# A change to a kernel

A Trainium2 kernel in Tile. Each change is traced through the code before it is run; then its result is given, and at the end why.

## The inputs

From the reference program:

~~~python
D_MODEL = 1024
BATCH = 1
SEQ = 256
DEPTH = 2
CTX_LEN = 256
GRID_W = 64
NORM_EPS = 1e-6
GDN_HEADS = 8
GDN_HEAD_DIM = 128
GDN_WIDTH = GDN_HEADS * GDN_HEAD_DIM
GDN_CHUNK = 64
QKV_CONV = 5
CMLP_GROUPS = 4
CMLP_CHUNK = 128
CMLP_WIDTH = 512
CMLP_GROUP_DIM = CMLP_WIDTH // CMLP_GROUPS
POOL_WINDOWS = (2, 4, 8, 16)
POOL_GROUPS = 4
POOL_WIDTH = 512
POOL_GROUP_DIM = POOL_WIDTH // POOL_GROUPS
N_BRANCH = 3
IN_SIZES = (GDN_WIDTH, GDN_WIDTH, GDN_WIDTH, GDN_WIDTH, 2 * GDN_HEADS, 2 * GDN_HEADS,
            CMLP_WIDTH, CMLP_WIDTH, POOL_WIDTH, N_BRANCH * D_MODEL)
IN_COLS = sum(IN_SIZES)
N_EXPERTS = 16
EXPERT_FF = 1024
EC_CAPACITY = 2
kernel_name = 'hybrid_gdn_cmlp_pool_ecmoe_dit'
~~~

The reference program's inputs, by name, type and shape:

~~~text
x: float32 [1, 256, 1024]
c: float32 [1, 1024]
ctx: float32 [1, 256, 1024]
c_ctx: float32 [1024]
w_ada: float32 [2, 1024, 6144]
b_ada: float32 [2, 6144]
norm1_w: float32 [2, 1024]
norm2_w: float32 [2, 1024]
w_in: float32 [2, 1024, 8736]
qkv_conv_w: float32 [2, 5, 3072]
gdn_a_log: float32 [2, 2, 8]
gdn_dt_bias: float32 [2, 2, 8]
gdn_norm_w: float32 [2, 128]
cmlp_ln_w: float32 [2, 512]
cmlp_ln_b: float32 [2, 512]
cmlp_w_s: float32 [2, 4, 128, 128]
cmlp_b_s: float32 [2, 4, 128]
pool_w: float32 [2, 4, 128, 128]
pool_scale: float32 [2, 512]
w_br_a: float32 [2, 1024, 1024]
w_br_b: float32 [2, 512, 1024]
w_br_c: float32 [2, 512, 1024]
w_out: float32 [2, 1024, 1024]
w_router: float32 [2, 1024, 16]
w_gate: float32 [2, 16, 1024, 1024]
w_up: float32 [2, 16, 1024, 1024]
w_down: float32 [2, 16, 1024, 1024]
final_norm_w: float32 [1024]
~~~

## The kernel

This version passes the check below. Parts that the changes do not touch are left out, as marked.

~~~python
import numpy as np
import concourse.bass as bass
from concourse import mybir
F32 = mybir.dt.float32
F32R = mybir.dt.float32r
U32 = mybir.dt.uint32
I32 = mybir.dt.int32
AF = mybir.ActivationFunctionType
ALU = mybir.AluOpType
AX = mybir.AxisListType
PSUM = bass.MemoryType.PSUM
DRAM = bass.MemoryType.DRAM
D = 1024
EPS = 1e-6
NH = 8
WINDOWS = (2, 4, 8, 16)
NE = 16
CAP = 32
BIG = 1e30
COL_Q, COL_K, COL_V, COL_Z = 0, 1024, 2048, 3072
COL_AB = 4096
COL_U, COL_VG, COL_P = 4128, 4640, 5152
COL_G = 5664
LEVELS = (1, 2, 4, 8, 16)
C_ID, C_ONE, C_CUM, C_NB, C_NM, C_IC, C_PX, C_IOTA, C_PCOL = 0, 128, 256, 512, 768, 1088, 1120, 1632, 1888
C_LEN = 1890
# ... lines 27 to 51 left out
        same = (r // (2 * b)) == (q // (2 * b))
# ... lines 53 to 90 left out
PAGE = 2048
PAGES = 25
UNIT = 32
class Tl:
    def __init__(s, prog, shape, dt, space, name, lim):
        s.prog, s.shape, s.dt, s.space, s.name, s.lim = prog, list(shape), dt, space, name, lim
        n = 1
        for d in shape[1:]:
            n *= d
        s.n = n
        s.size = -(-n // UNIT) * UNIT
        s.addr, s.alive, s.left, s.first, s.last = None, False, 0, None, None
        s.writes, s.reads, s.pe = [], [], None
# ... lines 104 to 119 left out
class Page:
    def __init__(s, i, dt, cls=None):
        s.i, s.dt, s.cls, s.tile = i, dt, cls, None
    def real(s, prog):
        if s.tile is None:
            s.tile = prog.pool.tile([128, PAGE], s.dt, tag=f"page{s.i}", bufs=1, name=f"page{s.i}")
        return s.tile
class View:
    def __init__(s, tile, chain=()):
        s.tile, s.chain = tile, chain
    def __getitem__(s, i):
        return View(s.tile, s.chain + ((0, i),))
    def rearrange(s, pat, /, **kw):
        return View(s.tile, s.chain + ((1, pat, kw),))
    def bitcast(s, dt):
        return View(s.tile, s.chain + ((2, dt),))
    def to_broadcast(s, sh):
        return View(s.tile, s.chain + ((3, sh),))
    def rows(s, off, dims):
        return View(s.tile, s.chain + ((4, off, dims),))
    def ap(s, addr):
# ... lines 141 to 153 left out
    def real(s):
        return s.ap(s.tile.addr)
# ... lines 156 to 158 left out
    def __init__(s, prog, eng):
        s.prog, s.eng = prog, eng
    def __getattr__(s, fn):
        return lambda *a, **k: s.prog.record(s.eng, fn, a, k)
# ... lines 163 to 179 left out
class Prog:
    def __init__(s, nc, pool, banks, limits):
        s.nc, s.pool, s.banks = nc, pool, banks
        s.probe = Page(0, F32).real(s)
        s.ops, s.bias, s.gate, s.win, s.limits = [], 0, 0, limits["window"], limits
        s.tensor, s.vector, s.scalar, s.gpsimd = (Eng(s, (e,)) for e in ("pe", "dve", "act", "pool"))
        s.sync = Eng(s, ("dma",))
        s.ad = Eng(s, ("act", "dve"))
        s.any = Eng(s, ("act", "dve", "pool"))
        s.av, s.vg = Eng(s, ("act", "dve")), Eng(s, ("dve", "pool"))
    def tile(s, shape, dt=F32, name="", lim=None):
        return View(Tl(s, shape, dt, "sbuf", name, lim))
    def bank(s, name="", lim="ps"):
        return View(Tl(s, [128, 512], F32, "psum", name, lim))
    def dram(s, ap, name=""):
        t = Tl(s, list(ap.shape), F32, "dram", name, None)
        t.addr = ap
        return View(t)
# ... lines 198 to 201 left out
        op.succ, op.tiles, op.deps = [], {}, set()
# ... lines 203 to 252 left out
        def free(ap):
            n = 1
            for d in tuple(ap.shape)[1:]:
                n *= d
            return n
        def views():
            for v in list(op.a) + list(op.k.values()):
                if not isinstance(v, View) and hasattr(v, "shape") and hasattr(v, "ap"):
                    yield v
# ... lines 262 to 281 left out
        rate = 1.92 if wide == 2 and not psum and op.fn in ("copy", "tensor_copy", "tensor_scalar", "scale") else 0.96
# ... lines 283 to 285 left out
    def order(s):
# ... lines 287 to 289 left out
        N = len(ops)
# ... lines 291 to 298 left out
        use = lambda t: ([("ps", 1)] if t.space == "psum" else [("sb", t.size)]) + (
            [(t.lim, 1)] if t.lim in s.limits else [])
        tiles = []
# ... lines 302 to 376 left out
        def release(t):
            t.alive = False
            for r, z in use(t):
                prof[r][front[0]:t.last + 1] -= z
            give(t, t.addr)
# ... lines 382 to 392 left out
        same = {"pe": 0.0, "act": 155.0, "dve": 130.0, "pool": 105.0, "dma": 1000.0}
# ... lines 394 to 398 left out
        def backlog(o, x):
            return sum(ops[y[1]].cost[o] for y in ready[o] if y < x and len(ops[y[1]].eng) == 1 and not started[y[1]])
# ... lines 401 to 405 left out
        while left:
# ... lines 407 to 423 left out
            for e in engines:
# ... lines 425 to 440 left out
                while queues:
# ... lines 442 to 450 left out
                    if started[op.i]:
                        continue
                    if len(op.eng) > 1 and any(
                            o != e and max(freeat[o], now) + op.cost[o] + backlog(o, x) < now + op.cost[e] for o in op.eng):
                        aside.append(x)
                        tries += 1
                        continue
                    if op.i - front[0] > op.win or front[0] < op.gate or not alloc(op):
                        aside.append(x)
                        tries += 1
# ... lines 461 to 502 left out
    def emit(s, out):
        eng = {"pe": s.nc.tensor, "act": s.nc.scalar, "dve": s.nc.vector, "pool": s.nc.gpsimd, "dma": s.nc.sync}
        r = lambda v: v.real() if isinstance(v, View) else v
        for op in out:
            a, k, fn = [r(v) for v in op.a], {n: r(v) for n, v in op.k.items()}, op.fn
            if fn == "copy":
                fn = "tensor_copy"
                if op.on == "act":
# ... lines 511 to 522 left out
XAT = 4
CALLS = (-2, -1)
EAT = 8
EARLY = 3
LATE = 600
ORDER = ((), (), (0, 1), (2, 3))
FILL = (3, 1, 1)
ROOM = dict(w=0, wa=4096)
EVERY = (0.6, 1.4)
NY = 2
WIN = (2000, 1200, 5000)
class Mix:
    def __init__(s, l, k, full):
        s.l, s.k, s.full = l, k, full
        s.off, s.qoff = 256 * k, 256 * k if l == 0 else 0
        s.ya = [None] * 4
class Net:
    def __init__(s, tc, t, out, dbg=None):
        s.tc, s.t, s.out = tc, t, out
    def act(s, out, in_, func, **kw):
        s.nc.scalar.activation(out, in_, func, **kw)
    def tt(s, out, a, b, op, eng=None):
        (eng or s.nc.vector).tensor_tensor(out, a, b, op=op)
    def mm(s, out, lhsT, rhs, start, stop, chk=True):
        s.nc.tensor.matmul(out, lhsT, rhs, start=start, stop=stop, skip_group_check=not chk)
    def bc_rows(s, ap, off, dims):
        if isinstance(ap, View):
            return ap.rows(off, dims)
        return bass.AP(tensor=ap.tensor, offset=ap.offset + off, ap=[[0, 128]] + dims)
    def mod_rows(s, l, k, c):
        return s.modd[l][c // 2].rows((64 * (c % 2) + k) * 512, [[32 * 512, 2], [1, 512]])
    def bank(s, name):
        return s.p.bank(name)
    def rsqrt(s, out, x, shape):
        V = s.nc.vector
        y = s.p.tile([128] + shape, F32, name="rq")
        p = s.p.tile([128] + shape, F32, name="rq")
        V.tensor_scalar(out.bitcast(I32), x.bitcast(I32), -0.5, float(0x5f3759df), op0=ALU.mult, op1=ALU.add)
        for _ in range(2):
            s.tt(y, out, out, ALU.mult)
            s.tt(y, y, x, ALU.mult)
            V.tensor_scalar(p, y, 0.375, -1.25, op0=ALU.mult, op1=ALU.add)
            s.tt(p, p, y, ALU.mult)
            V.scalar_tensor_tensor(out, p, 1.875, out, op0=ALU.add, op1=ALU.mult)
    def rms_scale(s, out, ss):
        v = s.p.tile([128, 2], F32, name="rm")
        s.nc.vector.tensor_scalar(v, ss, 1.0 / D, EPS, op0=ALU.mult, op1=ALU.add)
        s.rsqrt(out, v, [2])
    def run(s):
        tc, t = s.tc, s.t
        limits = dict(w=4, hi=5, wa=5, we=16, fill=0.92, window=800, spare=0, clock=4096 / 1.2, share=0.45, quad=4, room=ROOM)
        with tc.tile_pool(name="sb", bufs=1) as sb, tc.tile_pool(name="ps", bufs=1, space=PSUM) as ps, \
                tc.tile_pool(name="dram", bufs=1, space=DRAM) as dp, tc.manual_schedule():
            banks = [ps.tile([128, 512], F32, name=f"bank{i}") for i in range(8)]
            s.p = s.nc = Prog(tc.nc, sb, banks, limits)
            s.modd = [[s.p.dram(dp.tile([128, 512], F32, name=f"mod{l}{g}")) for g in range(3)] for l in range(2)]
            s.rowsd = [[s.p.dram(dp.tile([48, 256], F32, name=f"rows{l}{k}")) for k in range(2)] for l in range(2)]
            s.record()
            s.p.emit(s.p.order())
    def record(s):
        nc, t, p = s.nc, s.t, s.p
        craw = p.tile([128, 8, 2], F32, name="craw")
        nc.sync.dma_start(craw, t["cs"])
        s.cst = p.tile([128, C_LEN], F32, name="cst")
        nc.sync.dma_start(s.cst[:, 0:C_CUM], t["cst"][:, 0:C_CUM])
        c = s.cst
        s.ident = c[:, C_ID:C_ID + 128]
        s.ones = c[:, C_ONE:C_ONE + 128]
        s.cum = c[:, C_CUM:C_CUM + 256].rearrange("p (d i) -> p d i", d=2)
# ... lines 592 to 594 left out
        s.px = c[:, C_PX:C_PX + 512].rearrange("p (g i) -> p g i", g=4)
        s.iota = c[:, C_IOTA:C_IOTA + 256]
        s.pcol = c[:, C_PCOL:C_PCOL + 2]
        s.onesr = p.tile([16, 128], F32R, name="onesr")
        nc.vector.tensor_copy(s.onesr, s.ones[0:16, :])
        s.cs32 = p.tile([128, 8, 32], F32, name="cs32")
        nc.vector.memset(s.cs32, 0.0)
        cth = p.tile([128, 8, 2], F32, name="cth")
# ... lines 603 to 605 left out
        s.sel4 = p.tile([4, 4, 32], F32, name="sel4")
        nc.vector.tensor_copy(s.sel4, s.ident[0:4, 0:4, None].to_broadcast([4, 4, 32]))
        s.xs = [None, None]
        s.rows = [t["ctx"], t["x"]]
        s.xin = [p.tile([128, 2, D], F32, name="xin") for _ in range(2)]
        nc.sync.dma_start(s.xin[0], s.rows[0].rearrange("(t p) d -> p t d", p=128))
        s.small = {}
        for n, sh in (("n1", [128, 2, 8]), ("conv", [128, 2, 24, 5]), ("psc", [128, 2, 4]), ("wr", [128, 2, 8, 16]),
                      ("alog", [128, 2, 16]), ("dtb", [128, 2, 16]), ("gnw", [128, 2, 128])):
            s.small[n] = p.tile(sh, F32, name="sm_" + n)
        nc.sync.dma_start(s.small["n1"], t["n1"])
        s.A1 = p.tile([128, 2, 2, 8], F32, name="A1")
        s.B1 = p.tile([128, 2, 2, 8], F32, name="B1")
        s.later, s.calls, s.halves, s.shT, s.shw = [], 0, 0, {}, {}
        s.selA = p.tile([128, 2, 2], F32, name="selA")
        i4 = s.ident.rearrange("p (h a r) -> p h a r", h=2, a=2)
        s.tt(s.selA, i4[:, 0, :, 0:2], i4[:, 1, :, 0:2], ALU.add)
        for n, _ in enumerate(s.ada_in(0)):
            if n == EAT:
                s.mark = len(p.ops)
            if n == XAT:
                nc.sync.dma_start(s.xin[1], s.rows[1].rearrange("(t p) d -> p t d", p=128))
        p.bias = LATE
        nc.sync.dma_start(s.cst[:, C_CUM:C_LEN], t["cst"][:, C_CUM:C_LEN])
# ... lines 630 to 634 left out
        s.wr = p.tile([128, 2, 8, 32], F32, name="wr32")
# ... lines 636 to 640 left out
    def pump(s, every):
        s.calls += every
        while s.later and s.calls >= 1:
            s.calls -= 1
            win, s.p.win = s.p.win, 10 ** 9
            if next(s.later[0], None) is None:
                s.later.pop(0)
            s.p.win = win
    def flush(s):
        while s.later:
            s.pump(1)
    def layer(s, l):
# ... lines 653 to 656 left out
        s.hh = [p.tile([128, 2, 512], F32R, name="hh") for _ in range(4)]
        s.hl = [p.tile([128, 2, 512], F32R, name="hl") for _ in range(4)]
        hs = [s.norm_T(m) for m in ms]
        for m, h32 in zip(ms, hs):
            s.start(m, h32)
        s.later.append(s.ada(l, (1, 2)))
        if l == 0:
            s.later.append(s.ada_in(1))
        s.every, s.calls = EVERY[l], CALLS[l]
        s.gdn(l, ms, s.side(l, ms))
        s.flush()
# ... lines 668 to 675 left out
    def ada(s, l, groups):
        nc, t = s.nc, s.t
        for g in groups:
            ps = s.bank("ada")
            for kt in range(8):
                ws = []
                for a in range(2):
                    w = s.p.tile([128, 2, 512], F32, name="wada", lim="wa")
# ... lines 684 to 686 left out
                if kt == 0:
                    b = s.p.tile([4, 512], F32, name="bada")
# ... lines 689 to 694 left out
            mr = s.p.tile([128, 512], F32, name="mr")
            s.p.av.copy(mr, ps)
            nc.sync.dma_start(s.modd[l][g], mr)
            if g == 1:
                s.shift(l, mr)
    def shift(s, l, mr):
        nc = s.nc
        tp = s.bank("adaT")
        i4 = s.ident.rearrange("p (a h r) -> p a h r", a=2, h=2)[:, 1, :, 0:2]
        for q in range(4):
            s.mm(tp[:, 4 * q:4 * q + 4].rearrange("p (h r) -> p h r", h=2), mr[:, 128 * q:128 * q + 128], i4, True, True)
        s.shT[l] = s.p.tile([128, 2, 8], F32, name="shT")
        nc.vector.tensor_copy(s.shT[l].rearrange("p r (h q) -> p q h r", h=2), tp[:, 0:16].rearrange("p (q h r) -> p q h r", q=4, h=2))
        ps = s.bank("lgg")
        for r in range(2):
            for g in range(4):
                kt = 4 * r + g
                s.mm(ps[32 * g:32 * g + 32, 0:2], s.wr[:, l, kt, :], s.shT[l][:, :, kt], r == 0, r == 1)
        part = s.p.tile([128, 2], F32, name="shp")
        nc.vector.tensor_copy(part, ps[:, 0:2])
# ... lines 715 to 717 left out
        s.shw[l] = s.p.tile([128, 2, 16], F32, name="shw")
        nc.vector.tensor_copy(s.shw[l], out[:, 0:64].rearrange("p (r e) -> p r e", r=2)[:, :, 0:16])
    def ada_in(s, l):
        nc, t = s.nc, s.t
        for hf in range(2):
            ps = s.bank("ada")
            for kt in range(8):
                w = s.p.tile([128, 2, 512], F32, name="wada", lim="wa")
                nc.sync.dma_start(w, t["w_ada"][l, kt * 128:(kt + 1) * 128, 0:2048].rearrange("p (a f c) -> p a f c", a=2, f=2)[:, :, hf, :])
                if kt == 0:
                    b = s.p.tile([2, 512], F32, name="bada")
# ... lines 729 to 735 left out
            mr = s.p.tile([128, 512], F32, name="mr")
            s.p.av.copy(mr, ps)
            tp = s.bank("adaT")
            for q in range(4):
                s.mm(tp[:, 4 * q:4 * q + 4], mr[:, 128 * q:128 * q + 128], s.selA.rearrange("p a r -> p (a r)"), True, True)
            v = tp[:, 0:16].rearrange("p (q a r) -> p q a r", q=4, a=2)
            fs = slice(4 * hf, 4 * hf + 4)
            to = lambda a: a[:, l, :, fs].rearrange("p r q -> p q r")
            nc.vector.scalar_tensor_tensor(to(s.A1), v[:, :, 1, :], 1.0, s.small["n1"][:, l, fs, None].to_broadcast([128, 4, 2]),
                                           op0=ALU.add, op1=ALU.mult)
            nc.vector.tensor_copy(to(s.B1), v[:, :, 0, :])
    def wsplit(s, src, cols=256):
        nc = s.nc
        s.halves += 1
        early = s.halves % 2 == 1 and s.halves < 2 * EARLY
        if early:
            s.p.bias = s.mark - len(s.p.ops)
        w = s.p.tile([128, 4, cols], F32, name="w", lim="w")
        nc.sync.dma_start(w, src.rearrange("(k p) c -> p k c", p=128))
        hl = s.p.tile([128, 2, 4, cols], F32R, name="hl", lim="hi")
# ... lines 756 to 762 left out
    def block(s, x, kt):
        return x[kt] if len(x[0].tile.shape) == 2 else x[kt // 2][:, kt % 2, :]
    def proj(s, src, rng, xh=None, xl=None):
        s.pump(s.every)
        xh, xl = xh or s.hh, xl or s.hl
        n = rng.stop - rng.start
        w = [s.wsplit(src[512 * kh:512 * kh + 512, :]) for kh in range(src.shape[0] // 512)]
        units = []
        for u in range(n // 256):
            ps = s.bank("pj")
            v, bl = (ps[:, None, :], (u,)) if n == 512 else (ps.rearrange("p (b c) -> p b c", b=2), (0, 1))
            ops = [(b, 4 * kh + k, k, wt, xt) for kh, (hi, lo) in enumerate(w) for b in bl for k in range(4)
                   for wt, xt in ((hi, xh), (hi, xl), (lo, xh))]
            for z, (b, kt, k, wt, xt) in enumerate(ops):
                s.mm(v[:, b - bl[0], :], wt[:, k, 128 * b:128 * b + 128], s.block(xt, kt)[:, rng], z == 0,
                     z == len(ops) - 1, chk=False)
            units.append((v, slice(bl[0], bl[-1] + 1)))
        return units
    def proj_tok(s, src, offs, xh=None, xl=None):
        s.pump(s.every)
        xh, xl = xh or s.hh, xl or s.hl
        w = [s.wsplit(src[512 * kh:512 * kh + 512, :]) for kh in range(src.shape[0] // 512)]
        out = []
# ... lines 786 to 794 left out
    def start(s, m, h32):
        m.cl = s.p.tile([128, 2, 8, 16], F32, name="cl")
        s.decays(m.l, m.k, h32, m.cl)
    def gdn(s, l, ms, side):
        p = s.p
        Y, X = [], []
        for r in range(NY):
            Y.append(p.tile([128, 2, 2, 2, 128], F32, name="Y"))
            s.nc.gpsimd.memset(Y[r], 0.0)
            X.append(p.tile([128, 2, 2, 64], F32, name="X64"))
# ... lines 805 to 809 left out
        def keys():
            for j in range(4):
                qkv[j] = {}
                yield from s.heads_in(l, j, ms, qkv[j])
                for z in ORDER[j]:
                    zs[z] = s.heads_z(l, z, full)
                    yield 1
# ... lines 817 to 839 left out
    def norm_T(s, m):
        nc, l, k = s.nc, m.l, m.k
        x = s.xin[k] if l == 0 else s.p.tile([128, 2, D], F32, name="xin")
        ss = s.p.tile([128, 2], F32, name="ss")
        xr = x if l == 0 else s.xs[k]
        h32 = s.p.tile([128, 8, 256], F32, name="h32")
# ... lines 846 to 848 left out
        rs = s.p.tile([128, 2], F32, name="rstd")
# ... lines 850 to 865 left out
    def decays(s, l, k, h32, cl):
        nc = s.nc
        V = nc.vector
        w = s.p.tile([128, 8, 32], F32, name="wab")
# ... lines 870 to 872 left out
        T = lambda n: s.p.tile([128, 2, 16], F32, name=n)
# ... lines 874 to 888 left out
        V.tensor_scalar(den, e, 2.0, None, op0=ALU.add)
# ... lines 890 to 897 left out
        V.tensor_scalar(y, y, 0.0, None, op0=ALU.max)
        V.tensor_scalar(pl, pl, 2.0, None, op0=ALU.mult)
        s.tt(pl, pl, y, ALU.add)
        ea = s.p.tile([128, 16], F32, name="ea")
        s.act(ea, s.small["alog"][:, l, :], AF.Exp)
        V.tensor_scalar(ea, ea, -1.0, None, op0=ALU.mult)
        g = s.p.tile([128, 2, 16], F32, name="g")
# ... lines 905 to 923 left out
        rw = s.p.tile([128, 256], F32, name="rw")
        V.tensor_copy(rw[0:48, :], tp[0:48, 0:256])
        nc.sync.dma_start(s.rowsd[l][k], rw[0:48, :])
    def cols32(s, name, ws, xs):
        ps = s.bank(name + "g")
        for r in range(2):
            for g in range(4):
                s.mm(ps[32 * g:32 * g + 32, 0:256], ws[4 * r + g], xs[4 * r + g], r == 0, r == 1)
        part = s.p.tile([128, 256], F32, name=name + "p")
        s.p.av.copy(part, ps[:, 0:256])
        out = s.bank(name)
        for i in range(2):
            s.mm(out[:, 32 * i:32 * i + 32], part[:, 128 * i:128 * i + 128], s.identc, True, True)
        return out
    def conv_silu(s, l, units, blk, out):
        cw = s.small["conv"]
        eng = s.nc.vector
        for v, bs in units:
            nb, n = (bs.stop - bs.start, out.tile.shape[2])
            raw = s.p.tile([128, nb, n], F32, name="raw")
            s.act(raw, v, AF.Copy)
            for b in range(nb):
                st = lambda a: a.rearrange("p (s t) -> p s t", t=256)
                acc, c, x = s.p.tile([128, n], F32, name="acc"), cw[:, l, blk + bs.start + b, :], st(raw[:, b, :])
# ... lines 948 to 953 left out
                th = s.p.tile([128, n], F32, name="th")
                s.act(th, acc, AF.Tanh, scale=0.5)
                eng.scalar_tensor_tensor(out[:, bs.start + b, :], th, 1.0, acc, op0=ALU.add, op1=ALU.mult)
    def to_tokens(s, src, off, name):
        ps = s.bank(name).rearrange("p (t h c) -> p t h c", t=2, h=2)
        for i in range(2):
            for h in range(2):
                s.nc.tensor.transpose(ps[:, i, h, :], src[:, h, off + 128 * i:off + 128 * i + 128], s.ident)
        return ps
    def norms(s, src, n):
        S = n // 256
        q2 = s.p.tile([128, 2, n], F32, name="q2")
# ... lines 966 to 972 left out
        part = s.p.tile([128, 128 * S], F32, name="ssp")
# ... lines 974 to 977 left out
        out = s.p.tile([128, S, 2, 2], F32, name="ssq")
# ... lines 979 to 981 left out
    def heads_in(s, l, j, ms, out):
# ... lines 983 to 986 left out
        kf = s.p.tile([128, 2, 512], F32, name="kf")
# ... lines 988 to 990 left out
        vf = s.p.tile([128, 2, 512], F32, name="vf")
        s.conv_silu(l, s.proj(col(COL_V), al), 16 + 2 * j, vf)
        vts = []
        for m in ms:
            vts.append(s.p.tile([128, 2, 2, 128], F32, name="vt"))
            s.act(vts[-1], s.to_tokens(vf, m.off, "vp"), AF.Copy)
        yield 1
        qT = s.p.tile([128, 2, qs.stop - qs.start], F32, name="qT")
# ... lines 999 to 1003 left out
    def keys(s, m, kf):
        nc = s.nc
        kp = s.to_tokens(kf, m.off, "kp")
        ss = s.p.tile([128, 2, 2], F32, name="ssk")
        for i in range(2):
            for h in range(2):
                sq = s.p.tile([128, 128], F32, name="sq")
                s.act(sq, kp[:, i, h, :], AF.Square, accum_out=ss[:, i, h:h + 1])
        rk = s.p.tile([128, 2, 2], F32, name="rk")
        nc.vector.tensor_scalar(ss, ss, 4.0 * EPS, None, op0=ALU.add)
        s.rsqrt(rk, ss, [2, 2])
        kt = s.p.tile([128, 2, 2, 128], F32, name="kt")
# ... lines 1016 to 1022 left out
        kT = s.p.tile([128, 2, 256], F32, name="kT")
        s.act(kT, kps, AF.Copy)
        return kt, kT
    def heads_solve(s, m, j, qkv, slot):
        nc, l, k, full, cl = s.nc, m.l, m.k, m.full, m.cl
        V, G = nc.vector, nc.gpsimd
# ... lines 1029 to 1031 left out
        MT = s.p.tile([128, 2, 2, 2, 128], F32, name="MT")
        attn = qt = None
        if full:
            attn = s.p.tile([128, 2, 2, 2, 128], F32, name="attn")
            qt = s.p.tile([128, 2, 2, 2, 128], F32, name="qt")
        for i in range(2):
            ts = slice(128 * i, 128 * i + 128)
            R = []
            for kind in range(3):
                r = None
                if full or kind != 1:
                    r = s.p.tile(B4, F32, name="R")
# ... lines 1044 to 1051 left out
            E = s.p.tile(B4, F32, name="E")
# ... lines 1053 to 1056 left out
            Eb = s.p.tile(B4, F32, name="Eb")
# ... lines 1058 to 1062 left out
        Y = s.inverse(MT, *slot)
        return Y, attn, qt
    def col(s, cl, j):
        return lambda i, kind: cl[:, i, kind, 4 * j:4 * j + 4].rearrange("p (d h) -> p d h", d=2)
    def heads_scan(s, m, j, qkv, sol, S):
        nc, k, full, cl = s.nc, m.k, m.full, m.cl
        V, G = nc.vector, nc.gpsimd
# ... lines 1070 to 1074 left out
        if full:
            o = s.p.tile(B4, F32, name="o")
        for n in range(2):
            vb = s.p.tile(B4, F32, name="vb")
            kd = s.p.tile(B4, F32, name="kd")
# ... lines 1080 to 1100 left out
            vn = s.p.tile(B4, F32, name="vn")
# ... lines 1102 to 1121 left out
            S2 = s.p.tile(B4, F32, name="S")
            if S is None:
                V.tensor_copy(S2, sp2)
            else:
                sd = s.p.tile(B4, F32, name="sd")
# ... lines 1127 to 1130 left out
            S = S2
        return o, S
    def heads_z(s, l, j, ms):
        B4 = [128, 2, 2, 128]
        out = []
        for zv in s.proj_tok(s.t["w_in"][l][:, COL_Z + 256 * j:COL_Z + 256 * j + 256], [m.off for m in ms]):
            zv = zv.rearrange("p t (h c) -> p t h c", h=2)
            zs = s.p.tile(B4, F32, name="zs")
            s.act(zs, zv, AF.Tanh, scale=0.5)
            s.nc.vector.scalar_tensor_tensor(zs, zs, 1.0, zv, op0=ALU.add, op1=ALU.mult)
            s.tt(zs, zs, s.small["gnw"][:, l, None, None, :].to_broadcast(B4), ALU.mult, s.nc.gpsimd)
            out.append(zs)
        return out
    def heads_out(s, m, j, o, sq4, zs):
        nc = s.nc
        V, G = nc.vector, nc.gpsimd
        B4 = [128, 2, 2, 128]
        osq = s.p.tile(B4, F32, name="osq")
        s.tt(osq, o, o, ALU.mult, G)
        so = s.p.tile([128, 2, 2], F32, name="so")
        V.reduce_sum(so, osq, axis=AX.X)
        V.scalar_tensor_tensor(so, so, 1.0 / 128, sq4, op0=ALU.mult, op1=ALU.add)
        ro = s.p.tile([128, 2, 2], F32, name="ro")
# ... lines 1154 to 1156 left out
        yp = s.bank("yp").rearrange("p (h c) -> p h c", h=2)
# ... lines 1158 to 1160 left out
        m.ya[j] = s.p.tile([128, 2, 256], F32, name="ya")
        s.act(m.ya[j], yp, AF.Copy)
    def inverse(s, MT, Y, XF):
        nc = s.nc
        V, G = nc.vector, nc.gpsimd
        C5 = [128, 2, 2, 2, 32]
        Q = [slice(32 * q, 32 * q + 32) for q in range(4)]
        def cps(name):
            return s.bank(name)[:, 0:256].rearrange("p (t d h c) -> p t d h c", t=2, d=2, h=2)
        units = [(i, d, h) for i in range(2) for d in range(2) for h in range(2)]
        X = YT = None
        for lv in range(5):
# ... lines 1173 to 1177 left out
            Pn = s.p.tile(C5, F32, name="Pn")
            for i in range(2):
                s.tt(Pn[:, i], pp[:, i], s.nm[:, lv, :, None, :].to_broadcast([128, 2, 2, 32]), ALU.mult)
            X2 = s.p.tile(C5, F32, name="Xc")
# ... lines 1182 to 1190 left out
            X = X2
            YT = s.p.tile(C5, F32, name="Yc")
# ... lines 1193 to 1207 left out
        Pn = s.p.tile([128, 2, 2, 32], F32, name="P32")
# ... lines 1209 to 1223 left out
        H = (slice(0, 64), slice(64, 128))
# ... lines 1225 to 1228 left out
        Pn = s.p.tile([128, 2, 2, 64], F32, name="P64")
# ... lines 1230 to 1237 left out
    def chunk_mlp(s, l, ms, rng, yb):
        nc, t = s.nc, s.t
        V, G = nc.vector, nc.gpsimd
        win = t["w_in"][l]
        lnw = s.p.tile([128, 512], F32, name="lnw")
        nc.sync.dma_start(lnw, s.bc_rows(t["lnw"], 512 * l, [[1, 512]]))
        lnb = s.p.tile([128, 512], F32, name="lnb")
        nc.sync.dma_start(lnb, s.bc_rows(t["lnb"], 512 * l, [[1, 512]]))
        wsb = s.p.tile([128, 4, 128], F32, name="wsb")
        nc.sync.dma_start(wsb, t["ws"][:, l])
        bsb = s.p.tile([128, 512], F32, name="bsb")
        nc.sync.dma_start(bsb, s.bc_rows(t["bs"], 512 * l, [[1, 512]]))
        vgs = [s.p.tile([128, 2, 512], F32, name="vg") for m in ms]
# ... lines 1251 to 1254 left out
        for vg in vgs:
            mv = s.p.tile([128, 2, 2], F32, name="mv")
            for i in range(2):
                bn = s.p.tile([128, 6], F32, name="bn")
                V.bn_stats(bn, vg[:, i, :])
                V.bn_aggr(mv[:, i, :], bn)
            rs = s.p.tile([128, 2], F32, name="lnr")
            ve = s.p.tile([128, 2], F32, name="ve")
# ... lines 1263 to 1268 left out
        for c in range(2):
            ug = s.p.tile([128, 2, rng.stop - rng.start], F32, name="ug")
# ... lines 1271 to 1273 left out
            for z, vg in enumerate(vgs):
# ... lines 1275 to 1279 left out
                mx = s.p.tile([128, 2, 2, 128], F32, name="mx")
# ... lines 1281 to 1284 left out
    def pooling(s, l, ms, yc):
        nc, t = s.nc, s.t
        win = t["w_in"][l]
        pwb = s.p.tile([128, 4, 128], F32, name="pwb")
        nc.sync.dma_start(pwb, t["pw"][:, l])
        pts = [s.p.tile([128, 2, 512], F32, name="pt") for m in ms]
# ... lines 1291 to 1294 left out
        for z, (m, p) in enumerate(zip(ms, pts)):
            for c in range(2):
                if m.k == 0:
                    pm = s.p.tile([128, 2, 2, 256], F32, name="pm")
                    nc.sync.dma_start(pm, t["pctx"][:, :, 2 * c:2 * c + 2, :])
                pp = s.bank("pool").rearrange("p (g c) -> p g c", g=2)
                for g in range(2):
                    gg = 2 * c + g
                    gs = slice(128 * gg, 128 * gg + 128)
                    if m.k == 0:
                        for i in range(2):
# ... lines 1306 to 1309 left out
                pl = s.p.tile([128, 2, 256], F32, name="pl")
# ... lines 1311 to 1316 left out
    def split_x(s, src, name):
        hi, lo = [], []
        if src[0].tile.n > 512:
            src = [x[:, b, :] for x in src for b in range(2)]
        for x in src:
            sh = [128, 512] if x.tile.n > 512 else list(x.tile.shape)
            hi.append(s.p.tile(sh, F32R, name=name + "h"))
            lo.append(s.p.tile(sh, F32R, name=name + "l"))
            s.p.av.copy(hi[-1], x)
            s.tt(lo[-1], x, hi[-1].bitcast(F32), ALU.subtract, s.p.vg)
        return hi, lo
    def side(s, l, ms):
        t, V = s.t, s.nc.vector
        win = t["w_in"][l]
        ms = [m for m in ms if m.full]
        rng = slice(ms[0].off, 512)
        n = rng.stop - rng.start
        al = slice(0, n)
        gate = lambda br, c: s.proj(win[:, COL_G + 1024 * br + 256 * c:COL_G + 1024 * br + 256 * c + 256], rng)
        new = lambda name: s.p.tile([128, 2, n], F32, name=name)
# ... lines 1337 to 1341 left out
        for c in range(4):
# ... lines 1343 to 1359 left out
            yield 1
        for z, m in enumerate(ms):
            m.ts = slice(256 * z, 256 * z + 256)
            m.mg, m.ga = mg, ga
    def merge(s, m):
        l, k, nc, t = m.l, m.k, s.nc, s.t
        V = nc.vector
        if s.xs[k] is None:
            s.xs[k] = s.p.tile([128, 2, D], F32, name="xs")
            nc.sync.dma_start(s.xs[k], s.rows[k].rearrange("(t p) d -> p t d", p=128))
        x = s.xs[k]
        row = lambda name, ap: (lambda r: (nc.sync.dma_start(r, ap), r)[1])(s.p.tile([128, D], F32, name=name))
        g1 = row("g1", s.mod_rows(l, k, 2))
        V.tensor_scalar(g1, g1, 0.5, None, op0=ALU.mult)
        A2, n2 = row("A2", s.mod_rows(l, k, 4)), row("n2", s.bc_rows(t["n2"], l * D, [[1, D]]))
        V.scalar_tensor_tensor(A2, A2, 1.0, n2, op0=ALU.add, op1=ALU.mult)
        m.h = s.p.tile([128, 2, D], F32, name="h2")
        m.ss = s.p.tile([128, 2, 4], F32, name="ss2")
# ... lines 1378 to 1380 left out
        for c in range(4):
            (v, _), = s.proj(t["w_br_a"][l][:, 256 * c:256 * c + 256], slice(0, 256), *ya)
            gs, mc = m.ga[c][:, :, m.ts], m.mg[c][:, :, m.ts]
            V.scalar_tensor_tensor(gs, gs, 1.0, v, op0=ALU.add, op1=ALU.mult)
            y = s.p.tile([128, 2, 256], F32, name="mgs")
# ... lines 1386 to 1388 left out
        for c in range(4):
            v, = s.proj_tok(t["w_out"][l][:, 256 * c:256 * c + 256], (0,), mh, ml)
            cs = slice(256 * c, 256 * c + 256)
            tm = s.p.tile([128, 2, 256], F32, name="tm")
            s.tt(tm, v, g1[:, None, cs].to_broadcast([128, 2, 256]), ALU.mult)
            s.tt(x[:, :, cs], x[:, :, cs], tm, ALU.add, s.p.vg if c < 3 else V)
            sq = s.p.tile([128, 2, 256], F32, name="sq2")
            for i in range(2):
                s.act(sq[:, i, :], x[:, i, cs], AF.Square, accum_out=m.ss[:, i, c:c + 1])
            s.tt(m.h[:, :, cs], x[:, :, cs], A2[:, None, cs].to_broadcast([128, 2, 256]), ALU.mult, s.p.vg if c < 3 else V)
            hT = s.p.tile([128, 2, 256], F32, name="h2T")
            ps = s.bank("h2T").rearrange("p (a b) -> p a b", a=2)
            for a in range(2):
                for i in range(2):
                    kt = 2 * c + a
                    nc.tensor.transpose(ps[:, a, 128 * i:128 * i + 128], m.h[:, i, 128 * kt:128 * kt + 128], s.ident)
            s.p.av.copy(hT, ps)
            m.hT.append(hT)
    def route(s, m, XT, so):
        nc, t, l, k, h = s.nc, s.t, m.l, m.k, m.h
        V, G = nc.vector, nc.gpsimd
        if True:
            ss = s.p.tile([128, 2], F32, name="ss3")
            V.reduce_sum(ss, m.ss, axis=AX.X)
            rs = s.p.tile([128, 2], F32, name="rs2")
            s.rms_scale(rs, ss)
            lp = s.cols32("lg", [s.wr[:, l, kt, :] for kt in range(8)], [m.hT[kt // 2][:, kt % 2, :] for kt in range(8)])
            lg = s.p.tile([128, 2, 16], F32, name="lgs")
            for i in range(2):
                V.scalar_tensor_tensor(lg[:, i, :], lp[:, 32 * i:32 * i + 16], rs[:, i:i + 1], s.shw[l][:, k, :], op0=ALU.mult, op1=ALU.add)
            hh = [s.p.tile([128, D], F32R, name="h2h") for _ in range(2)]
            hl = [s.p.tile([128, D], F32R, name="h2l") for _ in range(2)]
            mx = s.p.tile([128, 2], F32, name="mx")
            V.reduce_max(mx, lg, axis=AX.X)
            V.tensor_scalar(mx, mx, -1.0, None, op0=ALU.mult)
            af = s.p.tile([128, 2, 16], F32, name="af")
            sm = s.p.tile([128, 2], F32, name="sm")
# ... lines 1426 to 1430 left out
            for i in range(2):
                nc.tensor.transpose(tp[0:16, 128 * i:128 * i + 128], af[:, i, :], s.ident)
            aT = s.p.tile([16, 2, 256], F32, name="aT")
            V.tensor_copy(aT[:, 0, :], tp[0:16, 0:256])
            tw = s.p.tile([16, CAP], F32, name="tw")
            ti = s.p.tile([16, CAP], U32, name="ti")
            for r in range(CAP // 8):
                e8 = slice(8 * r, 8 * r + 8)
                a, b = aT[:, r % 2, :], aT[:, (r + 1) % 2, :]
                V.max(tw[:, e8], a)
                V.max_index(ti[:, e8], tw[:, e8], a)
                if r < CAP // 8 - 1:
                    V.match_replace(b, tw[:, e8], a, -1.0)
            tf = s.p.tile([16, CAP], F32, name="tf")
            V.tensor_copy(tf, ti)
            for i in range(2):
                s.act(hh[i], h[:, i, :], AF.Copy, scale=rs[:, i:i + 1])
                V.scalar_tensor_tensor(hl[i], h[:, i, :], rs[:, i:i + 1], hh[i].bitcast(F32), op0=ALU.mult, op1=ALU.subtract)
            bd = s.p.tile([16, NE, CAP], F32R, name="bd")
            s.tt(bd, tf[:, None, :].to_broadcast([16, NE, CAP]),
                 s.ident[0:16, 0:16, None].to_broadcast([16, NE, CAP]), ALU.mult)
            ip = s.bank("idx")
            s.mm(ip, s.onesr, bd.rearrange("p e c -> p (e c)"), True, True)
            P = s.p.tile([128, 2, NE * CAP], F32R, name="P")
            for i in range(2):
                V.tensor_scalar(P[:, i, :], ip, s.pcol[:, i:i + 1], None, op0=ALU.is_equal)
            cp = s.bank("colT")
            for q in range(4):
                r = slice(32 * q, 32 * q + 32)
                s.mm(cp[r, 0:4], tf, s.ident[0:16, q:16:4], True, True)
                s.mm(cp[r, 4:8], tw, s.ident[0:16, q:16:4], True, True)
            ct = s.p.tile([128, 8], F32, name="ct")
            V.tensor_copy(ct, cp[:, 0:8])
            PT = s.p.tile([128, 4, 256], F32, name=f"PT{k}")
            for g in range(4):
                V.tensor_scalar(PT[:, g, :], s.iota, ct[:, g:g + 1], ct[:, 4 + g:5 + g], op0=ALU.is_equal, op1=ALU.mult)
            for kt in range(8):
                xp = s.bank("xg")
                ks = slice(128 * kt, 128 * kt + 128)
                for i in range(2):
                    s.mm(xp, hh[i][:, ks], P[:, i, :], i == 0, False)
                    s.mm(xp, hl[i][:, ks], P[:, i, :], False, i == 1)
                xv = xp.rearrange("p (e c) -> p e c", e=NE)
                sh = s.shT[l][:, k, kt:kt + 1]
                if kt % 2:
                    s.act(XT[kt][:, :, so:so + CAP], xv, AF.Identity, bias=sh)
                else:
                    V.tensor_scalar(XT[kt][:, :, so:so + CAP], xv, sh, None, op0=ALU.add)
        return PT
    def moe_start(s, l, streams):
        n = len(streams)
        XT = [s.p.tile([128, NE, CAP * n], F32, name="XT") for _ in range(8)]
        return dict(l=l, streams=streams, XT=XT, PT=[], g2=[])
    def moe_route(s, r, m):
        l, k = m.l, m.k
        r["PT"].append(s.route(m, r["XT"], CAP * len(r["PT"])))
        g = s.p.tile([128, D], F32, name=f"g2{k}")
        s.nc.sync.dma_start(g, s.mod_rows(l, k, 5))
        r["g2"].append(g)
    def moe(s, r):
        nc, t = s.nc, s.t
        l, streams, XT, PT, g2 = r["l"], r["streams"], r["XT"], r["PT"], r["g2"]
        n = len(streams)
        ns = CAP * n
        xs = [s.xs[k] for k in streams]
        last = l == 1
        for e in range(NE):
            s.expert(l, e, n, ns, XT, g2)
            if e % 4 == 3:
                for z, k in enumerate(streams):
                    for i in range(2):
                        for dh in range(2):
                            ds = slice(512 * dh, 512 * dh + 512)
                            cb = s.bank("cmb")
                            s.mm(cb, PT[z][:, e // 4, 128 * i:128 * i + 128], s.yst[z][:, ds], True, True)
                            s.tt(xs[z][:, i, ds], xs[z][:, i, ds], cb, ALU.add)
        if last:
            s.final(xs[0])
    def final(s, x):
        nc = s.nc
        fw = s.p.tile([128, D], F32, name="fw")
        nc.sync.dma_start(fw, s.bc_rows(s.t["fnw"], 0, [[1, D]]))
        o = s.p.tile([128, 2, D], F32, name="fo")
        sq = s.p.tile([128, 2, D], F32, name="sq2")
        ss = s.p.tile([128, 2, 2], F32, name="ssf")
        for i in range(2):
            for h in range(2):
                cs = slice(512 * h, 512 * h + 512)
                s.act(sq[:, i, cs], x[:, i, cs], AF.Square, accum_out=ss[:, i, h:h + 1])
                s.tt(o[:, i, cs], x[:, i, cs], fw[:, cs], ALU.mult, nc.gpsimd)
        s2 = s.p.tile([128, 2], F32, name="ssf")
        nc.vector.reduce_sum(s2, ss, axis=AX.X)
        rs = s.p.tile([128, 2], F32, name="rsf")
        s.rms_scale(rs, s2)
        for i in range(2):
            s.p.ad.scale(o[:, i, :], o[:, i, :], rs[:, i:i + 1])
            nc.sync.dma_start(s.out[128 * i:128 * i + 128, :], o[:, i, :])
    def wexp(s, src):
        w = s.p.tile([128, 2, D], F32, name="we", lim="we")
        s.nc.sync.dma_start(w, src.rearrange("(k p) c -> p k c", p=128))
        return w
    def expert(s, l, e, n, ns, XT, g2):
        nc, t = s.nc, s.t
        V = nc.vector
        if e % 4 == 0:
            s.yst = [s.p.tile([128, D], F32, name="yst") for z in range(n)]
        wg, wu, wd = t["w_gate"][l, e], t["w_up"][l, e], t["w_down"][l, e]
        hid = s.p.tile([128, 512], F32, name="hid")
        sg = s.p.tile([128, 512], F32, name="sg")
        if n == 2:
            ga, up = s.bank("ga"), s.bank("up")
        else:
            ga = up = s.bank("gu")
        for kk in range(4):
            a = s.wexp(wg[256 * kk:256 * kk + 256, :])
            b = s.wexp(wu[256 * kk:256 * kk + 256, :])
            for q in range(2):
                kt = 2 * kk + q
                for z, (w, ps) in enumerate(((a, ga), (b, up))):
                    for hf in range(2):
                        r = 64 * hf if n == 2 else 64 * z + 32 * hf
                        s.mm(ps[r:r + ns, :], XT[kt][:, e, :], w[:, q, 512 * hf:512 * hf + 512], kt == 0, kt == 7)
        r = slice(0, 128) if n == 2 else slice(64, 128)
        s.act(sg[r], ga[0:r.stop - r.start], AF.Silu)
        s.tt(hid[r], sg[r], up[r], ALU.mult)
        m = r.stop - r.start
        tp = s.bank("hT")[:, 0:4 * m].rearrange("p (c m) -> p c m", c=4)
        for c in range(4):
            nc.tensor.transpose(tp[:, c, :], hid[r, 128 * c:128 * c + 128], s.ident[r, r])
        hT = s.p.tile([128, 4, 2, ns], F32, name="hT")
        V.tensor_copy(hT.rearrange("p c h s -> p c (h s)"), tp)
        yp = s.bank("yp")
        nq = 2 if n == 2 else 4
        w = D // nq
        for kk in range(4):
            a = s.wexp(wd[256 * kk:256 * kk + 256, :])
            for q in range(2):
                ft = 2 * kk + q
                for dq in range(nq):
                    s.mm(yp[ns * dq:ns * dq + ns, 0:w], hT[:, ft % 4, ft // 4, :], a[:, q, w * dq:w * dq + w],
                         ft == 0, ft == 7)
        ro = 32 * (e % 4)
        for z in range(n):
            for dq in range(nq):
                r, cs = slice(ns * dq + 32 * z, ns * dq + 32 * z + 32), slice(w * dq, w * dq + w)
                s.tt(s.yst[z][ro:ro + 32, cs], yp[r, 0:w], g2[z][r, cs], ALU.mult)
def build(tc, t, out):
    Net(tc, t, out).run()
def kernel(**inputs):
    import concourse.bacc as _bacc
    import concourse.tile as _tile
    from concourse.bass_utils import run_bass_kernel_spmd as _run
    nc = _bacc.Bacc("TRN2", target_bir_lowering=False, num_devices=1)
    arrays, t = {}, {}
    for name, a in _layouts(inputs).items():
        arrays[f"in_{name}_dram"] = a
        t[name] = nc.dram_tensor(f"in_{name}_dram", a.shape, mybir.dt.from_np(a.dtype), kind="ExternalInput").ap()
    out = nc.dram_tensor("out_0_dram", (256, D), F32, kind="ExternalOutput").ap()
    with _tile.TileContext(nc) as tc:
        build(tc, t, out)
    r = _run(nc, [arrays], core_ids=[0])
    return np.asarray(r.results[0]["out_0_dram"]).reshape(1, 256, D)
~~~

## The check

Each version is built for the chip and then run in the instruction-level simulator with its race detector on. The run must end, and the outputs must be finite and agree with the reference within bounds. A version can fail by a data race, a semaphore race, a deadlock, NaN or inf, wrong values, a read of memory that it has not written, or a refusal by the build. The simulator fills memory that was never written with NaN and refuses most reads of bytes that still belong to an earlier tile. Tile gives a tile its slot at its first write; tiles of one tag take their slots in the order in which the code first writes them, while other ready work may be reordered; a deadlock over slots is found when the kernel is built. The race detector takes semaphore waits and drains, with what follows from them, as order. Queue order serves between TensorE's matmuls and transposes, except in the row-tile case below; on another engine it does not order a compute instruction's write after an earlier compute instruction's read, whatever the distance. It also counts as data races, when nothing orders them, two engines on one PSUM bank and 32-partition quadrant, reads included; two matmuls from different row tiles of one tiling mode into one bank and quadrant; and two Pool instructions in which different Q7 cores both read or both write the same 16 partitions, the cores being counted from each operand's start partition. A wait on an engine's compute instruction covers its earlier compute instructions. Most reads of SBUF or PSUM bytes last written under another tensor's name are refused, padding included.

## Change 1, to the kernel above

~~~diff
--- before.py
+++ after.py
@@ -616,7 +616,7 @@
         nc.sync.dma_start(s.small["n1"], t["n1"])
         s.A1 = p.tile([128, 2, 2, 8], F32, name="A1")
         s.B1 = p.tile([128, 2, 2, 8], F32, name="B1")
-        s.later, s.calls, s.halves, s.shT, s.shw = [], 0, 0, {}, {}
+        s.later, s.calls, s.halves, s.shT, s.shw, s.PL = [], 0, 0, {}, {}, {}
         s.selA = p.tile([128, 2, 2], F32, name="selA")
         i4 = s.ident.rearrange("p (h a r) -> p h a r", h=2, a=2)
         s.tt(s.selA, i4[:, 0, :, 0:2], i4[:, 1, :, 0:2], ALU.add)
@@ -1459,11 +1459,15 @@
                 r = slice(32 * q, 32 * q + 32)
                 s.mm(cp[r, 0:4], tf, s.ident[0:16, q:16:4], True, True)
                 s.mm(cp[r, 4:8], tw, s.ident[0:16, q:16:4], True, True)
-            ct = s.p.tile([128, 8], F32, name="ct")
-            V.tensor_copy(ct, cp[:, 0:8])
+                s.mm(cp[r, 8:9], tf, s.ident[0:16, 15:16], True, True)
+                s.mm(cp[r, 9:10], tw, s.ident[0:16, 15:16], True, True)
+            ct = s.p.tile([128, 10], F32, name="ct")
+            V.tensor_copy(ct, cp[:, 0:10])
             PT = s.p.tile([128, 4, 256], F32, name=f"PT{k}")
             for g in range(4):
                 V.tensor_scalar(PT[:, g, :], s.iota, ct[:, g:g + 1], ct[:, 4 + g:5 + g], op0=ALU.is_equal, op1=ALU.mult)
+            s.PL[k] = s.p.tile([128, 256], F32, name=f"PL{k}")
+            V.tensor_scalar(s.PL[k], s.iota, ct[:, 8:9], ct[:, 9:10], op0=ALU.is_equal, op1=ALU.mult)
             for kt in range(8):
                 xp = s.bank("xg")
                 ks = slice(128 * kt, 128 * kt + 128)
@@ -1494,16 +1498,38 @@
         ns = CAP * n
         xs = [s.xs[k] for k in streams]
         last = l == 1
+        w = 512 if n == 2 else 256
+        gq = s.p.tile([128, w], F32, name="gq")
+        for q in range(4):
+            r, z, dq = slice(32 * q, 32 * q + 32), q % n, q // n
+            s.p.any.copy(gq[r, :], g2[z][r, w * dq:w * dq + w])
         for e in range(NE):
-            s.expert(l, e, n, ns, XT, g2)
-            if e % 4 == 3:
-                for z, k in enumerate(streams):
+            yp = s.expert(l, e, n, ns, XT)
+            if e < NE - 1:
+                for z in range(n):
+                    for dq in range(4 // n):
+                        r, cs = slice(ns * dq + 32 * z, ns * dq + 32 * z + 32), slice(w * dq, w * dq + w)
+                        ro = 32 * (e % 4)
+                        s.tt(s.yst[z][ro:ro + 32, cs], yp[r, 0:w], g2[z][r, cs], ALU.mult)
+            if e % 4 == 3 and e < NE - 1 or e == NE - 2:
+                rows = slice(0, 32 * (e % 4) + 32)
+                for z in range(n):
                     for i in range(2):
                         for dh in range(2):
                             ds = slice(512 * dh, 512 * dh + 512)
                             cb = s.bank("cmb")
-                            s.mm(cb, PT[z][:, e // 4, 128 * i:128 * i + 128], s.yst[z][:, ds], True, True)
+                            s.mm(cb, PT[z][rows, e // 4, 128 * i:128 * i + 128], s.yst[z][rows, ds], True, True)
                             s.tt(xs[z][:, i, ds], xs[z][:, i, ds], cb, ALU.add)
+        yl = s.p.tile([128, w], F32, name="yl")
+        s.tt(yl, yp[:, 0:w], gq, ALU.mult)
+        for i in range(2):
+            for h in range(0, 4, 512 // w):
+                cb = s.bank("cmb")
+                for q in range(h, h + 512 // w):
+                    r, z, dq = slice(32 * q, 32 * q + 32), q % n, q // n
+                    s.mm(cb[:, w * (q - h):w * (q - h) + w], s.PL[streams[z]][r, 128 * i:128 * i + 128], yl[r, :], True, True)
+                z, ds = h % n, slice(w * (h // n), w * (h // n) + 512)
+                s.tt(xs[z][:, i, ds], xs[z][:, i, ds], cb, ALU.add)
         if last:
             s.final(xs[0])
     def final(s, x):
@@ -1529,7 +1555,7 @@
         w = s.p.tile([128, 2, D], F32, name="we", lim="we")
         s.nc.sync.dma_start(w, src.rearrange("(k p) c -> p k c", p=128))
         return w
-    def expert(s, l, e, n, ns, XT, g2):
+    def expert(s, l, e, n, ns, XT):
         nc, t = s.nc, s.t
         V = nc.vector
         if e % 4 == 0:
@@ -1569,11 +1595,7 @@
                 for dq in range(nq):
                     s.mm(yp[ns * dq:ns * dq + ns, 0:w], hT[:, ft % 4, ft // 4, :], a[:, q, w * dq:w * dq + w],
                          ft == 0, ft == 7)
-        ro = 32 * (e % 4)
-        for z in range(n):
-            for dq in range(nq):
-                r, cs = slice(ns * dq + 32 * z, ns * dq + 32 * z + 32), slice(w * dq, w * dq + w)
-                s.tt(s.yst[z][ro:ro + 32, cs], yp[r, 0:w], g2[z][r, cs], ALU.mult)
+        return yp
 def build(tc, t, out):
     Net(tc, t, out).run()
 def kernel(**inputs):
~~~

### Trace

1. The hunks in order.
- `record`: adds the dict `s.PL`.
- `route`: two more matmuls per `q` into `cp[r, 8:9]` and `cp[r, 9:10]` of bank "colT"; `ct` grows to [128, 10]; a new tile `s.PL[k]` [128, 256] is written by VectorE.
- `moe`: new tile `gq` [128, w]; the `yst` multiply moves in from `expert` and is skipped for e = 15; the combine runs at e = 3, 7, 11, 14 over `rows`; new tile `yl`; new matmuls into banks "cmb" with operands on partitions `r`.
- `expert`: loses `g2` and returns `yp`.

2. The new "colT" matmuls. `tf` is [16, 32] as lhsT and the rhs is `s.ident[0:16, 15:16]`, shape [16, 1], so the output is [32, 1] at partitions 32q and holds expert 15's indices, then its weights.
- Row tile: both operands start at partition 0, the same row tile as the two matmuls before them, so TensorE queue order serves.
- Clearing: each is a single group with start and stop True. A later start clears bits, not data, and nothing here accumulates, so columns 0:8 survive.
- Coverage: q = 0..3 writes all 128 partitions of columns 8 and 9, so `V.tensor_copy(ct, cp[:, 0:10])` reads only written bytes.
- Width: an fp32 matmul with one output column is new; the Trainium skill does not say that it is refused.

3. `s.PL[k]`. It takes the form of the `PT` lines, with two fp32 pointer scalars from `ct`. Row 32q+c is the weighted one-hot of expert 15's slot c, repeated in each quadrant. `route` writes it under key `k = m.k`, and `moe` reads `s.PL[streams[z]]`, the same key that `xs` uses. It is written whole before that read.

4. `gq`. Is every row written, and from the matching gate columns?
- n = 2, w = 512: q = 0 gives z 0, dq 0; q = 1 gives z 1, dq 0; q = 2 gives z 0, dq 1; q = 3 gives z 1, dq 1. `yp` rows are `ns * dq + 32 * z` = 64·dq + 32·z = 0, 32, 64, 96, which equals 32q.
- n = 1, w = 256: z = 0, dq = q, rows 32q.
All four quadrants are written, input and output on the same partitions, all in SBUF, so any of act, dve and pool is legal. If two of the copies land on Pool, the cores counted from each operand's start partition are 0 and 1 both times, but the partitions differ, so no shared 16 partitions arise. How `emit` lowers `copy` on pool is partly left out.

5. The moved `yst` multiply. `4 // n` is 2 or 4, equal to `nq`, and `w` equals `D // nq`. The slices are those of the removed block, recorded at the same point after the expert's matmuls. For e = 0, 5, 14, `ro` = 0, 32, 64. No explicit wait goes with the removed block; dependencies come from the tiles.

6. The combine condition parses as (`e % 4 == 3 and e < 15`) or `e == 14`.
- e = 3, 7, 11: `rows` = 0:128, as before.
- e = 14: `rows` = 0:96, group `14 // 4` = 3. `yst` was allocated at e = 12 and rows 0, 32, 64 were written by experts 12, 13, 14.
Rows 96:128 are never written and never read. The K = 96 matmul starts at partition 0 and has its own bank `cb`, one matmul per bank. The slice is what keeps the unwritten rows out.

7. `yl`. `s.tt(yl, yp[:, 0:w], gq, ALU.mult)` has one PSUM input and one SBUF input on VectorE. Expert 15's down matmuls write rows `ns * dq : ns * dq + ns` for all dq: 0:64 and 64:128 for n = 2, four blocks of 32 for n = 1, columns 0:w. The read is fully covered.

8. The final matmuls for n = 2. `512 // w` = 1, so h = 0, 1, 2, 3 and each bank `cb` gets one matmul, `q = h`, output `cb[:, 0:512]`. Operands are `PL[r, ...]` [32, 128] and `yl[r, :]` [32, 512], both starting at 32q. Then `z = h % 2` and `ds` = 0:512 for h = 0, 1 and 512:1024 for h = 2, 3, matching step 4. A bank from the eight fixed tiles is reused only after the VectorE add has read it, and the next matmul waits on that read, so different row tiles in one physical bank are ordered through VectorE here.

9. The final matmuls for n = 1. Does this case occur? The lines of `layer` that call `moe_start` are left out. The printed code has n = 1 branches in `expert`, `qoff` depends on `l == 0`, `side` filters on `m.full`, and `final(xs[0])` must be the x stream, which points to one stream in layer 1.
With w = 256, `512 // w` = 2 and h = 0, 2.
- i = 0, h = 0: one bank `cb`. q = 0 writes `cb[:, 0:256]` with operands at partitions 0:32. q = 1 writes `cb[:, 256:512]` with operands at partitions 32:64.
- h = 2: q = 2 with operands at 64:96 and q = 3 with operands at 96:128 share the next bank.
- i = 1 repeats both pairs.
The values are right: `ds` = 0:512 and 512:1024.

10. Are those pairs ordered? The Trainium skill's page "TensorE: Matmul & The Clock Gate" states that the row tile follows the start partition of lhsT and rhs, and that K = 32 matmuls in distinct row groups run concurrently. Both matmuls have K = 32 and M = 128, so one tiling mode, row tiles 0 and 32, and each writes all four quadrants of the same bank. The Trainium skill's page "PSUM — Partial Sum Buffer" states that different row tiles must not access one bank at the same time and that such writes raise the collision error; disjoint columns do not separate them. Tile gives two TensorE instructions queue order only. Both matmuls read `yl` and `PL`, neither reads the other's output, and no other engine touches `cb` between them: the add reads all 512 columns after both. `Tl` carries a `pe` field whose use in `record` is left out; a reordering by `order` alone adds no semaphore wait. No printed line orders the pair.

11. Space. Growth is 1 KiB per `PL`, and up to 2 KiB each for `gq` and `yl`, inside the fixed pages; `alloc` is left out, so no total can be formed. `yp` is still released after one round of VectorE reads.

12. Weighing. Steps 2 to 8 close, with small open risks in the one-column matmul and the unseen allocator. Steps 9 and 10 give a conflict on every schedule of the single-stream layer: two matmuls from different row tiles into one bank and quadrant. The forecast is a data race at the first such "cmb" pair in layer 1.

Verdict before the run: it fails with a data race (chance of passing: 9 in 100).

### Result

The version failed with a data race.

~~~text
PsumBankConflict: PSUM bank conflict (core 0): PE WRITE(bank0_65) and the earlier PE WRITE(bank0_65) both use PSUM bank 0, partitions 0-31, and nothing orders them: the earlier instruction is PE instruction #14240 and engine PE is only synchronized with PE instructions through #14239. PSUM collision: two Tensor Engine matmuls from different row tiles (stationary operands at SBUF partitions 0 and 32, tiling mode 32x128) write the same PSUM bank quadrant (partitions 0-127 and 0-127) without ordering. The PE array runs different row tiles of one tiling mode concurrently; on trn2 this is NRT error 1004 (PSUM_COLLISION) at 4 or more fp32 columns per matmul and silently wrong sums at 1-2 columns.
Prior Instruction I-19890 :  PE Matmult wait:S[DVE_49]>=2617 out=[dt.float32@bank0_65_set:[[512, 128], [1, 256]]] in=[dt.float32@page13_17941_set+512:[[2048, 32], [1, 256]], dt.float32@page13_17941_set+256:[[2048, 32], [1, 128]]] start_tensor_calc=True stop_tensor_calc=True tile_size=(32, 128) tile_position=(0, 0) 
Current Instruction I-19891 :  PE Matmult out=[dt.float32@bank0_65_set+256:[[512, 128], [1, 256]]] in=[dt.float32@page13_17941_set+66048:[[2048, 32], [1, 256]], dt.float32@page13_17941_set+65792:[[2048, 32], [1, 128]]] start_tensor_calc=True stop_tensor_calc=True tile_size=(32, 128) tile_position=(32, 0)  update:S[PE_49]+=2
~~~

## Trying a fix

Step 10 found it. I-19890 at tile_position (0, 0) is q = 0 writing `cb[:, 0:256]`; I-19891 at (32, 0), with no wait, is q = 1 at offset 256 of the same bank0_65. The pairs q = 2, 3 and i = 1 repeat it.

~~~diff
--- before.py
+++ after.py
@@ -1524,11 +1524,10 @@
         s.tt(yl, yp[:, 0:w], gq, ALU.mult)
         for i in range(2):
-            for h in range(0, 4, 512 // w):
+            for q in range(4):
                 cb = s.bank("cmb")
-                for q in range(h, h + 512 // w):
-                    r, z, dq = slice(32 * q, 32 * q + 32), q % n, q // n
-                    s.mm(cb[:, w * (q - h):w * (q - h) + w], s.PL[streams[z]][r, 128 * i:128 * i + 128], yl[r, :], True, True)
-                z, ds = h % n, slice(w * (h // n), w * (h // n) + 512)
-                s.tt(xs[z][:, i, ds], xs[z][:, i, ds], cb, ALU.add)
+                r, z, dq = slice(32 * q, 32 * q + 32), q % n, q // n
+                s.mm(cb[:, 0:w], s.PL[streams[z]][r, 128 * i:128 * i + 128], yl[r, :], True, True)
+                ds = slice(w * dq, w * dq + w)
+                s.tt(xs[z][:, i, ds], xs[z][:, i, ds], cb[:, 0:w], ALU.add)
         if last:
             s.final(xs[0])
~~~

Each `q` now has its own bank and one matmul, so live row tiles never share one. Reuse of a bank waits for the VectorE add, which waited for its matmul. Layer 0 is unchanged; with w = 256 the four adds cover columns 0:1024 and read only written ones. The single-stream tail takes eight banks in turn instead of four, with four more adds. Left-out allocator lines and the unchecked final values are the remaining risk, a small one. Chance of passing: 91 in 100.

The patched version passed the check.

The run confirms that one bank per `q` clears the conflict, and that the values stay within bounds (the patched version was not run on a chip). The patch cures the fault: each matmul has its own `cb`, and a reused bank waits for the add that read it. It keeps the whole change. It gives up the shared bank and the single 512-column add per pair, so the single-stream tail uses eight banks' turns and eight adds.

## Why change 1 failed

The rule: matmuls from different row tiles of one tiling mode must not write one PSUM bank and quadrant unordered, even at disjoint columns. It comes from the page on PSUM that step 10 names. Before the change the combine put one matmul, with operands from partition 0, into each `cb`, so no such pair existed.

A chip would be harmed too: at 256 fp32 columns, that page gives error 1004 (not run on a chip).

The trace in hindsight. Steps 9 and 10 decided it. Step 9 inferred n = 1 from the printed branches, because the lines of `layer` that call `moe_start` are left out; the 256-column outputs in the message confirm it. Step 10 left the `pe` field open; the message shows that it brought no wait between the two matmuls. The patched version keeps the one-column matmuls and the new tiles, so the check accepts what steps 2 and 11 left as small risks. Step 4's reading of the Pool cores, that the partitions differ, also holds.

To carry over. When a change feeds matmuls from operand slices that start at different 32-partition offsets, list for every loop case which matmuls share a PSUM bank. Matmuls from two row tiles of one tiling mode must not write one bank and quadrant on queue order alone, even at disjoint columns; separate banks or an order stronger than queue order, such as a semaphore wait, cure it.
